# A change to a kernel

A Trainium2 kernel in raw Bass. Each change is traced through the code before it is run; then its result is given, and at the end why.

## The inputs

From the reference program:

~~~python
D_MODEL = 1024
BATCH = 1
SEQ = 1024
DEPTH = 2
N_A_LAYERS = DEPTH // 2
N_B_LAYERS = DEPTH - N_A_LAYERS
PLE_DIM = 256
CONV_WIDTH = 31
CONV_EXPAND = 2
CONV_CH = CONV_EXPAND * D_MODEL
HEAD_DIM = 64
N_HEADS = D_MODEL // HEAD_DIM
ATTN_WIDTH = N_HEADS * HEAD_DIM
DILATION_GROUPS = ((128, 1), (512, 4), (2048, 16))
N_GROUPS = len(DILATION_GROUPS)
ROPE_THETA = 500000.0
ROPE_DIM = HEAD_DIM // 4
EPS = 1e-6
NEG_INF = -1e30
kernel_name = "yoco_conformer_dilated_hybrid"
_drawn_inputs = setup_inputs
def setup_inputs(seed: int = 0) -> dict:
    key = jax.random.key(seed)
    ks = jax.random.split(key, 20)
    f32 = jnp.float32
    def nrm(k, shape, fan_in):
        return jax.random.normal(k, shape, f32) * (fan_in ** -0.5)
    def gain(k, shape):
        return 1.0 + 0.02 * jax.random.normal(k, shape, f32)
    return {
        "x": jax.random.normal(ks[0], (BATCH, SEQ, D_MODEL), f32),
        "p": jax.random.normal(ks[1], (DEPTH, BATCH, SEQ, PLE_DIM), f32),
        "norm_g": gain(ks[2], (DEPTH, D_MODEL)),
        "w_in_a": nrm(ks[3], (N_A_LAYERS, D_MODEL, 3 * CONV_CH), D_MODEL),
        "conv_w": nrm(ks[4], (N_A_LAYERS, CONV_WIDTH, CONV_CH), CONV_WIDTH),
        "conv_b": 0.02 * jax.random.normal(ks[5], (N_A_LAYERS, CONV_CH), f32),
        "ln_g": gain(ks[6], (N_A_LAYERS, CONV_CH)),
        "ln_b": 0.02 * jax.random.normal(ks[7], (N_A_LAYERS, CONV_CH), f32),
        "w_out_a": nrm(ks[8], (N_A_LAYERS, CONV_CH, D_MODEL), CONV_CH),
        "kv_norm_g": gain(ks[9], (D_MODEL,)),
        "w_kv": nrm(ks[10], (D_MODEL, 2 * ATTN_WIDTH), D_MODEL),
        "k_norm_g": gain(ks[11], (HEAD_DIM,)),
        "w_in_b": nrm(ks[12], (N_B_LAYERS, D_MODEL, (N_GROUPS + 1) * ATTN_WIDTH), D_MODEL),
        "q_norm_g": gain(ks[13], (N_B_LAYERS, N_GROUPS, HEAD_DIM)),
        "w_out_b": nrm(ks[14], (N_B_LAYERS, ATTN_WIDTH, D_MODEL), ATTN_WIDTH),
        "ple_norm_g": gain(ks[15], (DEPTH, D_MODEL)),
        "w_ple_gate": nrm(ks[16], (DEPTH, D_MODEL, D_MODEL), D_MODEL),
        "w_ple_proj": nrm(ks[17], (DEPTH, PLE_DIM, D_MODEL), PLE_DIM),
    }
def setup_inputs(seed=0):
    import zlib
    import numpy as np
    out = dict(_drawn_inputs(seed))
    spreads = {}
    factors = {'norm_g': 6.3,
     'conv_b': 4.745,
     'ln_g': 8.0,
     'ln_b': 8.0,
     'kv_norm_g': 8.0,
     'k_norm_g': 8.0,
     'q_norm_g': 8.0,
     'ple_norm_g': 8.0}
    for name, (base, spread) in spreads.items():
        noise = np.random.default_rng([zlib.crc32(name.encode()), seed]).standard_normal(out[name].shape)
        drawn = base * np.exp(spread * noise) if base else spread * noise
        out[name] = __import__('jax').numpy.asarray(drawn.astype(out[name].dtype))
    for name, factor in factors.items():
        out[name] = (out[name] * factor).astype(out[name].dtype)
    return out
~~~

## The kernel

This version passes the check below. Parts that the changes do not touch are left out, as marked.

~~~python
from contextlib import ExitStack
import numpy as np
import concourse.bass as bass
from concourse import mybir
F32 = mybir.dt.float32
F32R = mybir.dt.float32r
BF16 = mybir.dt.bfloat16
ALU = mybir.AluOpType
ACT = mybir.ActivationFunctionType
AX = mybir.AxisListType
P = 128
D = 1024
S = 1024
CH = 2 * D
TAPS = 31
HEAD = 64
ROPE = HEAD // 4
PLE = 256
GROUPS = 3
EPS = 1e-6
HALF = 512
KT = D // P
CT = CH // P
# ... lines 24 to 30 stand in the diff
B_PROJ0 = B_OUTA + 2 * KT
B_GATE0 = B_PROJ0 + 2
B_V = B_GATE0 + KT
B_K = B_V + KT
B_QG = B_K + KT
B_OUTB = B_QG + 4 * PAIRS
B_PROJ1 = B_OUTB + KT
# ... lines 38 to 42 left out
V_CB = V_KV + KT
V_LNG = V_CB + CT
V_LNB = V_LNG + CT
V_KG = V_LNB + CT
V_QG = V_KG + 1
V_CW = V_QG + GROUPS
VECS = V_CW + CT * TAPS
RES = 4
QB = S // HALF
SPAN = 128
STEPS = [(b, hh, r) for b in range(QB) for hh in range(2) for r in range(RES)]
NEAR = HALF + SPAN
FAR = 2 * SPAN
MASKS = RES * NEAR + 2 * FAR
C1 = NEAR
C2 = 2 * HALF
def build(nc, xT, pT, vecs_in, w_in, cs_in, ident_in, blk_in, hind_in, mask_in, out):
# ... lines 60 to 62 left out
    o_dram = nc.dram_tensor("o_dram", (KT * P, S), F32, kind="Internal").ap()
    h_dram = nc.dram_tensor("h_dram", (P, KT * S), F32, kind="Internal").ap()
    with ExitStack() as ctx:
        KB = 1024
# ... lines 67 to 73 left out
        H_AT, U_AT, Y_AT, W_AT, T_AT = 0, 32 * KB, 96 * KB, 160 * KB, 184 * KB
# ... lines 75 to 77 left out
        YR = at("YR", [P, CT, S], F32R, Y_AT)
# ... lines 79 to 86 left out
        ident = at("ident", [P, P], F32, t); t += 512
        ident_b = at("ident_b", [P, P], BF16, t); t += 256
        hind = at("hind", [P, 2], F32, t); t += 32
        eps_d = at("eps_d", [P, 2], F32, t); t += 32
        stat = at("stat", [P, 96], F32, t); t += 384
# ... lines 92 to 99 left out
        part = at("part", [P, 2, S], F32, H_AT + 16 * KB + 256)
# ... lines 101 to 103 left out
        sg = at("sg", [P, 2, S], F32, T2 + 6 * KB)
# ... lines 105 to 107 left out
        cos = at("cos", [P, S], F32, H_AT)
        sin = at("sin", [P, S], F32, H_AT + 4 * KB)
        raw_g = at("raw_g", [P, S], F32, H_AT + 8 * KB)
        sqr = at("sqr", [P, S], F32, H_AT + 12 * KB)
        r_k = at("r_k", [P, S], F32, H_AT + 16 * KB)
        shuf = at("shuf", [P, S], F32, H_AT + 20 * KB)
        roped = at("roped", [P, S], F32, H_AT + 24 * KB)
        obuf = at("obuf", [P, S], F32, H_AT + 28 * KB)
# ... lines 116 to 118 left out
        qbuf = at("qbuf", [P, 2, GROUPS, S], F32, U_AT + 24 * KB)
# ... lines 120 to 122 left out
        psum = ctx.enter_context(nc.psum_tensor("psum", [P, 8 * HALF], F32))
        G = [psum[:, 0:S], psum[:, S:2 * S]]
# ... lines 125 to 127 left out
        SC = psum[:, 2 * HALF:5 * HALF]
        PT = psum[:, 5 * HALF:7 * HALF]
        MISC = psum[:, 7 * HALF:8 * HALF]
        def sem(name):
            return ctx.enter_context(nc.semaphore(name))
        w_raw_in = [sem(f"w_raw_in{s}") for s in range(2)]
        w_hi_done = sem("w_hi_done")
        w_split = sem("w_split")
        zero_set = sem("zero_set")
        gemm_done = sem("gemm_done")
        c_vecs, c_x, c_misc, c_ones = sem("c_vecs"), sem("c_x"), sem("c_misc"), sem("c_ones")
        n_sq, n_root, n_rec, n_tmp, n_hi, n_lo = (sem(s) for s in ("n_sq", "n_root", "n_rec", "n_tmp", "n_hi", "n_lo"))
        stat0 = sem("stat0")
        sig_ready, glu_ready, conv_step, y_ready = (sem(s) for s in ("sig_ready", "glu_ready", "conv_step", "y_ready"))
        z_ready, z_stored, sq_ready, stat_ready = (sem(s) for s in ("z_ready", "z_stored", "sq_ready", "stat_ready"))
        sums_zero, part_first, prod_ready, part_add, sum_add, sq_add, x_back = (
            sem(s) for s in ("sums_zero", "part_first", "prod_ready", "part_add", "sum_add", "sq_add", "x_back"))
        glu_pad, mean_copied, conv_odd = sem("glu_pad"), sem("mean_copied"), sem("conv_odd")
        ln_step, ln_root, ln_rec = sem("ln_step"), sem("ln_root"), sem("ln_rec")
        z_back = [sem("z_back0"), sem("z_back1")]
        y_cent, y_norm, y_silu, yz_ready, yz_hi, yz_lo = (sem(s) for s in ("y_cent", "y_norm", "y_silu", "yz_ready", "yz_hi", "yz_lo"))
        h_mix, h_sq, h_stat = sem("h_mix"), sem("h_sq"), sem("h_stat")
        p_in, p_hi, p_lo, proj_done, pp_ready = (sem(s) for s in ("p_in", "p_hi", "p_lo", "proj_done", "pp_ready"))
        gate_sig, gate_mul, h_gate, g_sq, g_stat = (sem(s) for s in ("gate_sig", "gate_mul", "h_gate", "g_sq", "g_stat"))
        v_ready, h_stored, rope_in = (sem(s) for s in ("v_ready", "h_stored", "rope_in"))
# ... lines 153 to 161 stand in the diff
        sc_ready, sc_max, m_chain, p_ready, p_sum = (sem(s) for s in ("sc_ready", "sc_max", "m_chain", "p_ready", "p_sum"))
        pt_ready, pt_copied, o_ready, l_chain, o_tok = (sem(s) for s in ("pt_ready", "pt_copied", "o_ready", "l_chain", "o_tok"))
        ot_ready, o_gated, o_stored = sem("ot_ready"), sem("o_gated"), sem("o_stored")
        o_back, h_back, o_hi, o_lo = sem("o_back"), sem("h_back"), sem("o_hi"), sem("o_lo")
        out_done = sem("out_done")
        block = ctx.enter_context(nc.Block())
        @block.sync
        def _(sp):
            def load(n, s):
                sp.dma_start(W_raw[:, s, :], w_in[bass.ds(n * P, P), :]).then_inc(w_raw_in[s], 16)
# ... lines 172 to 179 left out
        def _(pool):
            def split(n, j, s, reuse):
                pool.wait_ge(w_raw_in[s], (j + 1) * 16)
                if reuse:
                    pool.wait_ge(gemm_done, n - 1)
                pool.tensor_tensor(zero[:, 1:2], zero[:, 0:1], zero[:, 0:1], ALU.add)
# ... lines 186 to 197 left out
            def add_products(c, par, lo, hi):
                for k in range(lo, hi):
                    pool.wait_ge(prod_ready, c * (SIDE - 1) + k)
                    if k == 1:
                        pool.wait_ge(part_first, c + 1)
                    else:
                        pool.wait_ge(part_add, c * (SIDE - 1) + (k - 1))
                    pool.tensor_tensor(part[:, par, :], part[:, par, :], prod[:, k % 2, :],
                                       ALU.add).then_inc(part_add, 1)
# ... lines 207 to 244 left out
        def _(pe):
            def block_gemm(n, slot, acc, hi, lo, tiles, start=True, stop=True, ready=None):
                pe.wait_ge(w_split, n + 1)
                last = None
                for i, (wk, xk) in enumerate(tiles):
                    if ready is not None:
                        pe.wait_ge(ready[0], ready[1] + i + 1)
                    cols = slice(wk * P, wk * P + P)
                    parts = ((W_hi, hi), (W_hi, lo), (W_lo, hi))
                    for j, (w, x) in enumerate(parts):
                        for h in range(2):
                            half = slice(h * HALF, h * HALF + HALF)
                            last = pe.matmul(acc[:, half], w[:, slot, cols], x[:, xk, half],
                                             start=start and i == 0 and j == 0,
                                             stop=stop and i == len(tiles) - 1 and j == 2)
                return last
            full = [(k, k) for k in range(KT)]
            U_hi, U_lo = U[:, 0:KT, :], U[:, KT:2 * KT, :]
            Y_hi, Y_lo = YR[:, 0:KT, :], YR[:, KT:2 * KT, :]
            def add_stat(lhsT, squares, acc, start, stop, signal):
                for h in range(2):
                    half = slice(h * HALF, h * HALF + HALF)
                    last = pe.matmul(acc[:, half], lhsT, squares[:, half], start=start, stop=stop,
# ... lines 268 to 317 left out
            def ple(layer, b_proj, b_gate, with_stat):
                done, root = layer * KT, 8 * (1 if layer == 0 else 4)
                for m in range(KT):
# ... lines 321 to 326 left out
                    last = block_gemm(b_proj + m // 4, m // 4, G[m % 2], YR[:, PK:2 * PK, :],
# ... lines 328 to 332 left out
                def gate(m, par, lead):
                    if lead:
                        pe.wait_ge(pp_ready, done + KT - 1 + par)
                    else:
                        pe.wait_ge(gate_sig, m + (done - 1))
                    block_gemm(m + b_gate, par, G[par], U_hi, U_lo, full,
                               ready=(n_lo, root) if lead and par == 0 else None).then_inc(gemm_done, 1)
# ... lines 340 to 351 left out
            def value(m, par, lead):
# ... lines 353 to 356 left out
                block_gemm(m + B_V, par, G[par], U_hi, U_lo, full,
                           ready=(n_lo, 16) if lead and par == 0 else None).then_inc(gemm_done, 1)
# ... lines 359 to 366 left out
            def key(m, par, lead):
# ... lines 368 to 371 left out
                block_gemm(m + B_K, par, G[par], U_hi, U_lo, full).then_inc(gemm_done, 1)
# ... lines 373 to 375 left out
            key(1, 1, True)
            key_stat(1)
            with pe.Fori(1, KT // 2) as i:
                for u in range(2):
                    key(i * 2 + u, u, False)
                    pe.wait_ge(k_root, i * 2 + (u - 1))
# ... lines 382 to 400 stand in the diff
                    for r in range(RES):
                        col = (b * RES + r) * 8 + g
                        last = pe.matmul(MISC[:, col:col + 5:4],
# ... lines 404 to 423 stand in the diff
                kt = kpair[rows, par, :]
                q = [qbuf[rows, par, g, b * HALF + r:b * HALF + HALF:RES] for g in range(GROUPS)]
                near = NEAR if b else HALF
                pieces = [(0, 0, HALF)] + ([(0, HALF, NEAR)] if b else [])
                last = None
                for g, lo, hi in pieces:
                    k0 = b * HALF - (SPAN if b else 0)
# ... lines 431 to 436 left out
                for g, col, m0 in ((1, C1, RES * NEAR), (2, C2, RES * NEAR + FAR)):
                    pe.matmul(SC[:, col:col + n], q[g], kt[:, r:r + RES * n - (RES - 1):RES],
                              start=True, stop=False, skip_group_check=True)
                    m1 = m0 + FAR - n
                    last = pe.matmul(SC[:, col:col + n], ident_b[:, :], masks[:, m1:m1 + n],
                                     start=False, stop=True, skip_group_check=True)
                last.then_inc(sc_ready, 1)
            def key_tiles(b):
                return (NEAR if b else HALF) // P, (2 if b else 1)
            def turn_probs(s):
                b, hh, r = STEPS[s]
                nn, nf = key_tiles(b)
                cols = [k * P for k in range(nn)] + [C1 + k * P for k in range(nf)]
                for j, col in enumerate(cols):
                    last = pe.transpose(PT[:, j * P:j * P + P], prob[:, s % 2, col:col + P], ident[:, :])
                last.then_inc(pt_ready, 1)
            def weigh_values(s):
                b, hh, r = STEPS[s]
                nn, nf = key_tiles(b)
                k0 = (3 if b else 0)
                tiles = [k0 + k for k in range(nn)] + [KT + k * RES + r for k in range(nf)]
                for j, tile in enumerate(tiles):
                    last = pe.matmul(MISC[:, 0:HEAD], probT[:, s % 2, j * P:j * P + P],
                                     vtok[:, tile, hh * HEAD:hh * HEAD + HEAD],
# ... lines 461 to 515 stand in the diff
                if g:
# ... lines 517 to 523 stand in the diff
            with pe.Fori(1, PAIRS // 2 - 1) as i:
                for u in range(2):
# ... lines 526 to 531 stand in the diff
                block_gemm(m + B_OUTB, par, G[par], U_hi, U_lo, full,
                           ready=(o_lo, 0) if lead and par == 0 else None).then_inc(gemm_done, 1)
            pe.wait_ge(o_gated, 2 * PAIRS)
            out_b(0, 0, True)
            out_b(1, 1, True)
            feature_stat(KT + 1, GLU[:, :], h_stat, True, False, h_sq)
            with pe.Fori(1, KT // 2) as i:
# ... lines 539 to 544 left out
        def _(act):
# ... lines 546 to 549 left out
            act.dma_start(ident[:, :], ident_in).then_inc(c_misc, 16)
# ... lines 551 to 553 left out
            def root(signal, src=STAT, dst=R):
                act.activation(dst[:, :], src, ACT.Sqrt, bias=eps_d[:, 0:1]).then_inc(signal, 1)
# ... lines 556 to 564 left out
            def side_products(c, par, warm):
# ... lines 566 to 568 left out
                act.activation(part[:, par, :], glu[:, par, 0:S], ACT.Identity, scale=vec(c * TAPS + V_CW),
                               bias=vec(c + V_CB)).then_inc(part_first, 1)
                for k in range(1, SIDE):
                    if k > 2:
                        act.wait_ge(part_add, c * (SIDE - 1) + (k - 2))
                    elif not (isinstance(c, int) and c == 0):
                        act.wait_ge(part_add, c * (SIDE - 1) + (k - 2))
                    act.activation(prod[:, k % 2, :], glu[:, par, k:k + S], ACT.Copy,
                                   scale=vec(c * TAPS + (V_CW + k))).then_inc(prod_ready, 1)
# ... lines 578 to 622 left out
            def ln_silu(c):
                act.wait_ge(y_norm, c + 1)
                act.activation(Y[:, c, :], Y[:, c, :], ACT.Silu, scale=vecs[:, V_LNG + c:V_LNG + c + 1] if isinstance(c, int) else vecs[:, bass.ds(c + V_LNG, 1)],
                               bias=vecs[:, V_LNB + c:V_LNB + c + 1] if isinstance(c, int) else vecs[:, bass.ds(c + V_LNB, 1)]).then_inc(y_silu, 1)
# ... lines 627 to 648 left out
            def ple(layer, instance, with_stat):
                done = layer * KT
# ... lines 651 to 690 left out
            def value(m, j, par, first):
# ... lines 692 to 696 left out
                act.dma_start(v_dram[bass.ds(m * P, P), :], v_buf[par][:, :]).then_inc(v_stored[par], 16)
# ... lines 698 to 703 left out
            act.dma_start(cos[:, :], cs_in[0]).then_inc(rope_in, 16)
            act.dma_start(sin[:, :], cs_in[1]).then_inc(rope_in, 16)
            def key(m, par, first):
                act.wait_ge(gemm_done, m + (B_K + 1))
                if not first:
                    act.wait_ge(k_chain, m * 4 - 3)
                act.activation(raw_g[:, :], G[par], ACT.Copy, scale=vecs[:, V_KG:V_KG + 1]).then_inc(k_gain, 1)
                if not first:
                    act.wait_ge(k_stat, m)
                act.activation(sqr[:, :], G[par], ACT.Square).then_inc(k_sq, 1)
# ... lines 714 to 717 left out
            def key_store(m):
                act.wait_ge(k_ready, m + 1)
                act.dma_start(k_dram[bass.ds(m * P, P), :], roped[:, :]).then_inc(k_stored, 16)
# ... lines 721 to 731 left out
            act.wait_ge(gemm_done, B_QG)
            act.dma_start(masks[:, :], mask_in).then_inc(mask_in_s, 16)
            def load_pair(pair, par):
                act.dma_start(kpair[:, par, :], k_dram[bass.ds(pair * P, P), :]).then_inc(kv_in[par], 16)
                act.dma_start(vpair[:, par, :], v_dram[bass.ds(pair * P, P), :]).then_inc(kv_in[par], 16)
            load_pair(0, 0)
            load_pair(1, 1)
            def query(pair, g, first):
                act.wait_ge(gemm_done, pair * 4 + (B_QG + g + 1))
                if not first:
                    act.wait_ge(q_chain, pair * 9 + (3 * g - 1))
# ... lines 743 to 757 stand in the diff
                nn, nf = (NEAR, FAR) if b else (HALF, SPAN)
                tile = b * RES + r
                for g, col, n in ((0, 0, nn), (1, C1, nf), (2, C2, nf)):
                    at_ = par * 48 + tile * 6 + hh * 3 + g
                    dst = col if g < 2 else C1 + FAR
                    ins = act.activation(prob[:, s % 2, dst:dst + n], SC[:, col:col + n], ACT.Exp,
                                         bias=small[:, 4:5], scale=stat[:, at_:at_ + 1],
                                         accum_out=small[:, 8 + g:9 + g])
                ins.then_inc(p_ready, 1)
            def copy_turned(pair, s):
                b, hh, r = STEPS[s]
                n = (NEAR + FAR) if b else (HALF + SPAN)
                act.wait_ge(pt_ready, pair * 16 + (s + 1))
# ... lines 771 to 804 stand in the diff
                act.dma_start(Y[:, k, :], o_dram[k * P:k * P + P, :]).then_inc(o_back, 16)
            act.dma_start(H[:, :, :].rearrange("p k s -> p (k s)"), h_dram).then_inc(h_back, 16)
            act.wait_ge(o_back, KT * 16)
            with act.Fori(0, KT) as k:
                act.activation(U[:, k, :], Y[:, k, :], ACT.Copy).then_inc(o_hi, 1)
            stream_squares(1)
# ... lines 811 to 813 left out
        def _(dve):
            dve.memset(ones_d[:, :], 1.0 / D).then_inc(c_ones, 1)
            dve.memset(ones_c[:, :], 1.0 / CH).then_inc(c_ones, 1)
            dve.memset(eps_d[:, 0:1], EPS).then_inc(c_ones, 1)
            dve.memset(eps_d[:, 1:2], EPS * HEAD).then_inc(c_ones, 1)
            dve.wait_ge(c_vecs, 16)
            dve.wait_ge(c_ones, 4)
            def vec(col):
                return vecs[:, col:col + 1] if isinstance(col, int) else vecs[:, bass.ds(col, 1)]
            def norm(instance, roots, gain, hi, lo, recip=True):
                if recip:
                    dve.wait_ge(n_root, roots)
                    dve.reciprocal(R[:, :], R[:, :]).then_inc(n_rec, 1)
# ... lines 827 to 830 left out
                def scaled(k, scratch):
                    dve.scalar_tensor_tensor(out=scratch[:, :], in0=H[:, k, :], scalar=vec(k + gain), in1=R[:, :],
                                             op0=ALU.mult, op1=ALU.mult).then_inc(n_tmp, 1)
# ... lines 834 to 927 left out
            def residual(layer, n0, per):
                if layer == 0:
                    dve.wait_ge(x_back, 16)
                with dve.Fori(0, KT // 2) as i:
                    for u in range(2):
                        dve.wait_ge(gemm_done, i * (2 * per) + (n0 + (u + 1) * per))
                        dve.tensor_tensor(H[:, i * 2 + u, :], H[:, i * 2 + u, :], G[u], ALU.add).then_inc(h_mix, 1)
            def ple(layer, instance):
                done = layer * KT
# ... lines 937 to 941 left out
                def gate(m, first):
                    dve.wait_ge(gate_sig, m + (done + 1))
                    if not first:
                        dve.wait_ge(h_gate, m + done)
                    dve.tensor_tensor(TMP[:, :], SIG[:, :], Y[:, m + KT, :], ALU.mult).then_inc(gate_mul, 1)
                    dve.wait_ge(gate_mul, m + (done + 1))
                    dve.tensor_tensor(H[:, m, :], H[:, m, :], TMP[:, :], ALU.add).then_inc(h_gate, 1)
# ... lines 949 to 955 left out
            turn = list(range(ROPE // 2, ROPE)) + list(range(ROPE // 2)) + list(range(ROPE, 32))
            def key(m, first):
                dve.wait_ge(k_root, m + 1)
                dve.wait_ge(k_gain, m + 1)
                dve.reciprocal(r_k[:, :], r_k[:, :]).then_inc(k_rec, 1)
# ... lines 961 to 963 left out
                dve.tensor_tensor(raw_g2[:, :], raw_g[:, :], r_k[:, :], ALU.mult).then_inc(k_chain, 1)
# ... lines 965 to 967 left out
                dve.tensor_tensor(roped[:, :], raw_g2[:, :], cos[:, :], ALU.mult).then_inc(k_chain, 1)
                dve.stream_shuffle(shuf[:, :], raw_g2[:, :], turn).then_inc(k_chain, 1)
                dve.wait_ge(k_chain, m * 4 + 3)
                dve.tensor_tensor(shuf[:, :], shuf[:, :], sin[:, :], ALU.mult).then_inc(k_chain, 1)
                dve.wait_ge(k_chain, m * 4 + 4)
                dve.tensor_tensor(roped[:, :], roped[:, :], shuf[:, :], ALU.add).then_inc(k_ready, 1)
            raw_g2 = obuf
            dve.wait_ge(c_misc, 48)
            dve.tensor_copy(ident_b[:, :], ident[:, :]).then_inc(c_ones, 1)
            dve.wait_ge(rope_in, 32)
# ... lines 978 to 1002 stand in the diff
                dve.wait_ge(sc_ready, pair * 16 + (s + 1))
                if s > 0 or not first:
                    dve.wait_ge(p_ready, pair * 16 + s)
                nn, nf = (NEAR, FAR) if b else (HALF, SPAN)
                dve.tensor_reduce(small[:, 0:1], SC[:, 0:nn], AX.X, ALU.max).then_inc(m_chain, 1)
                far = SC[:, C1:C1 + 2 * (C2 - C1)].rearrange("p (g n) -> p g n", g=2)[:, :, 0:nf]
                dve.tensor_reduce(small[:, 1:3], far, AX.X, ALU.max).then_inc(m_chain, 1)
                dve.wait_ge(m_chain, pair * 48 + (3 * s + 2))
                at_ = par * 48 + (b * RES + r) * 6 + hh * 3
# ... lines 1012 to 1021 stand in the diff
                dve.wait_ge(l_chain, pair * 32 + (2 * s + 1))
                dve.reciprocal(lsum[:, s % 2:s % 2 + 1], lsum[:, s % 2:s % 2 + 1]).then_inc(l_chain, 1)
            def output(pair, s):
                b, hh, r = STEPS[s]
                dve.wait_ge(o_ready, pair * 16 + (s + 1))
                dve.wait_ge(l_chain, pair * 32 + (2 * s + 2))
                dve.tensor_scalar(otok[:, b * RES + r, hh * HEAD:hh * HEAD + HEAD], MISC[:, 0:HEAD],
                                  lsum[:, s % 2:s % 2 + 1], None, ALU.mult).then_inc(o_tok, 1)
            def gated(pair, par, b, first):
                dve.wait_ge(ot_ready, pair * 2 + (b + 1))
                if b == 0 and not first:
                    dve.wait_ge(o_stored, pair * 16)
                half = slice(b * HALF, b * HALF + HALF)
# ... lines 1035 to 1062 stand in the diff
                for u in range(2):
# ... lines 1064 to 1069 stand in the diff
            dve.wait_ge(h_back, 16)
            residual(1, B_OUTB, 1)
            ple(1, 4)
def ARENA_BASE(nc, size):
    return nc.sbuf_base - size
def kernel(x, p, norm_g, w_in_a, conv_w, conv_b, ln_g, ln_b, w_out_a, kv_norm_g, w_kv, k_norm_g,
           w_in_b, q_norm_g, w_out_b, ple_norm_g, w_ple_gate, w_ple_proj):
# ... lines 1077 to 1080 left out
    def cols(w, n0):
        return w[:, n0:n0 + P].reshape(-1, P, P).transpose(1, 0, 2).reshape(P, -1)
    def proj_blocks(w):
        return [np.concatenate([cols(w, (4 * j + m) * P) for m in range(4)], axis=1) for j in range(2)]
# ... lines 1085 to 1090 left out
    for c in range(CT):
        blocks += [cols(wa, part * CH + c * P) for part in range(3)]
    for m in range(KT):
        blocks += [cols(woa[0:D], m * P), cols(woa[D:CH], m * P)]
    blocks += proj_blocks(w_ple_proj[0])
    blocks += [cols(w_ple_gate[0], m * P) for m in range(KT)]
    blocks += [cols(w_kv, D + m * P) for m in range(KT)]
    blocks += [cols(w_kv, m * P) for m in range(KT)]
    for i in range(PAIRS):
        blocks += [cols(wb, g * D + i * P) for g in range(4)]
    blocks += [cols(wob, m * P) for m in range(KT)]
    blocks += proj_blocks(w_ple_proj[1])
    blocks += [cols(w_ple_gate[1], m * P) for m in range(KT)]
    w_all = np.concatenate(blocks, axis=0)
    def tiles(v):
        return v.reshape(-1, P).T
    vecs = np.concatenate([
        tiles(norm_g), tiles(ple_norm_g), tiles(kv_norm_g), tiles(conv_b), tiles(ln_g), tiles(ln_b),
# ... lines 1109 to 1116 left out
        for part in range(2):
# ... lines 1118 to 1120 left out
    ident = np.eye(P, dtype=f)
# ... lines 1122 to 1146 left out
~~~

## The check

Each version is built for the chip and then run in the instruction-level simulator with its race detector on. The run must end, and the outputs must be finite and agree with the reference within bounds. A version can fail by a data race, a semaphore race, a deadlock, NaN or inf, wrong values, a read of memory that it has not written, or a refusal by the build. The simulator fills memory that was never written with NaN and refuses most reads of bytes that still belong to an earlier tile.

## Change 1, to the kernel above

~~~diff
--- before.py
+++ after.py
@@ -24,7 +24,7 @@
 PK = PLE // P
 PAIRS = KT
 PAD = TAPS - 1
-SIDE = 7
+SIDE = 5
 MAIN = TAPS - SIDE
 B_ABZ = 0
 B_OUTA = B_ABZ + 3 * CT
@@ -153,9 +153,9 @@
         v_stored = [sem("v_stored0"), sem("v_stored1")]
         k_gain, k_sq, k_stat, k_root, k_rec, k_chain, k_ready, k_stored = (
             sem(s) for s in ("k_gain", "k_sq", "k_stat", "k_root", "k_rec", "k_chain", "k_ready", "k_stored"))
-        q_gain, q_sq, q_stat, q_root, q_rec, q_chain, q_ready = (
-            sem(s) for s in ("q_gain", "q_sq", "q_stat", "q_root", "q_rec", "q_chain", "q_ready"))
-        gate_ready = sem("gate_ready")
+        q_gain, q_sq, q_stat, q_kept, q_root, q_rec, q_chain, q_ready = (
+            sem(s) for s in ("q_gain", "q_sq", "q_stat", "q_kept", "q_root", "q_rec", "q_chain", "q_ready"))
+        gate_exp, gate_chain, gate_ready = sem("gate_exp"), sem("gate_chain"), sem("gate_ready")
         kv_in = [sem("kv_in0"), sem("kv_in1")]
         mask_in_s = sem("mask_in_s")
         v_turned, v_tok = sem("v_turned"), sem("v_tok")
@@ -382,19 +382,17 @@
                     key_stat(i * 2 + u)
             pe.wait_ge(k_root, KT - 1)
             key_stat(KT)
-            def project(pair, g, steps):
-                n = pair * 4 + (B_QG + g)
-                for part in steps:
-                    if part == 0:
-                        pe.wait_ge(q_sq, q_evac_before(pair, g))
-                        if g == 0:
-                            pe.wait_ge(gate_ready, pair) if not isinstance(pair, int) or pair > 0 else None
-                    tiles = [(k, k) for k in range(2 * part, 2 * part + 2)]
-                    last = block_gemm(n, g % 2, G[0], Y_hi, Y_lo, tiles, start=part == 0, stop=part == 3)
-                    if part == 3:
-                        last.then_inc(gemm_done, 1)
-            def q_evac_before(pair, g):
-                return pair * GROUPS + g
+            def project(pair, g, part):
+                if part == 0:
+                    if g:
+                        pe.wait_ge(q_sq, pair * GROUPS + g)
+                    elif not (isinstance(pair, int) and pair == 0):
+                        pe.wait_ge(gate_ready, pair)
+                tiles = [(k, k) for k in range(2 * part, 2 * part + 2)]
+                last = block_gemm(pair * 4 + (B_QG + g), g % 2, G[0], Y_hi, Y_lo, tiles,
+                                  start=part == 0, stop=part == 3)
+                if part == 3:
+                    last.then_inc(gemm_done, 1)
             def query_stats(pair, g):
                 pe.wait_ge(q_sq, pair * GROUPS + (g + 1))
                 for b in range(QB):
@@ -404,20 +402,16 @@
                                          sqr[:, b * HALF + r:b * HALF + HALF:RES], hind[:, :],
                                          start=True, stop=True, skip_group_check=True)
                 last.then_inc(q_stat, 1)
-            def turn_values(pair, par):
+            def turn_values(pair, par, rnd):
                 vt = vpair[:, par, :]
-                for rnd in range(4):
-                    bank = PT[:, (rnd % 2) * HALF:(rnd % 2) * HALF + HALF]
-                    if rnd >= 2:
-                        pe.wait_ge(v_tok, pair * 4 + (rnd - 1))
-                    for k in range(4):
-                        if rnd < 2:
-                            src = vt[:, (rnd * 4 + k) * P:(rnd * 4 + k + 1) * P]
-                        else:
-                            b = rnd - 2
-                            src = vt[:, b * HALF + k:b * HALF + HALF:RES]
-                        last = pe.transpose(bank[:, k * P:k * P + P], src, ident[:, :])
-                    last.then_inc(v_turned, 1)
+                bank = (PT[:, 0:HALF], PT[:, HALF:2 * HALF], MISC, PT[:, 0:HALF])[rnd]
+                for k in range(4):
+                    if rnd < 2:
+                        src = vt[:, (rnd * 4 + k) * P:(rnd * 4 + k + 1) * P]
+                    else:
+                        src = vt[:, (rnd - 2) * HALF + k:(rnd - 2) * HALF + HALF:RES]
+                    last = pe.transpose(bank[:, k * P:k * P + P], src, ident[:, :])
+                last.then_inc(v_turned, 1)
             def scores(pair, par, s):
                 b, hh, r = STEPS[s]
                 rows = slice(hh * HEAD, hh * HEAD + HEAD)
@@ -461,55 +455,72 @@
                                      start=j == 0, stop=j == len(tiles) - 1)
                 last.then_inc(o_ready, 1)
             def turn_output(pair, b):
-                pe.wait_ge(o_tok, pair * 16 + (b + 1) * 8)
                 for r in range(RES):
                     last = pe.transpose(MISC[:, r:HALF:RES], otok[:, b * RES + r, :], ident[:, :])
                 last.then_inc(ot_ready, 1)
             def attend(pair, par, first, project_next):
-                pe.wait_ge(kv_in[par], (pair + (2 - par)) * 16)
-                if not first:
-                    pe.wait_ge(pt_copied, pair * 16)
-                turn_values(pair, par)
-                pe.wait_ge(v_tok, pair * 4 + 4)
-                pe.wait_ge(q_ready, pair * GROUPS + GROUPS)
+                done = pair * 16
                 for s in range(16):
-                    b, hh, r = STEPS[s]
+                    if s == 0:
+                        pe.wait_ge(kv_in[par], (pair + (2 - par)) * 16)
+                        pe.wait_ge(q_ready, pair * GROUPS + GROUPS)
                     if s > 0 or not first:
-                        pe.wait_ge(p_ready, pair * 16 + s)
+                        pe.wait_ge(p_ready, done + s)
                     scores(pair, par, s)
-                    if s > 0:
-                        pe.wait_ge(p_sum, pair * 16 + s)
-                        if s > 1:
-                            pe.wait_ge(pt_copied, pair * 16 + (s - 1))
-                        turn_probs(s - 1)
-                    if project_next:
-                        project(pair + 1, s // 4, [s % 4])
-                    if s > 0:
-                        pe.wait_ge(pt_copied, pair * 16 + s)
-                        misc_free(pair, s - 1, first)
-                        weigh_values(s - 1)
-                    if project_next and s % 4 == 0 and s > 0:
-                        pe.wait_ge(o_tok, pair * 16 + s)
-                        query_stats_in(pair + 1, s // 4 - 1)
-                    if s == 8:
+                    if s == 2:
+                        if not first:
+                            pe.wait_ge(v_tok, pair * 4 + 3)
+                            turn_output(pair - 1, 1)
+                            pe.wait_ge(o_gated, pair * 2)
+                        pe.wait_ge(v_tok, pair * 4 + 4)
+                    if s >= 2 or not first:
+                        pe.wait_ge(pt_copied, done + (s - 1))
+                        if s - 2 > 0 or not first:
+                            pe.wait_ge(o_tok, done + (s - 2))
+                        if s == 11:
+                            pe.wait_ge(o_gated, pair * 2 + 1)
+                        if project_next and s in (6, 10, 14):
+                            pe.wait_ge(q_kept, pair * GROUPS + (GROUPS + (s - 2) // 4))
+                        weigh_values((s - 2) % 16)
+                    if s == 1:
+                        if not first:
+                            pe.wait_ge(pt_copied, done)
+                        turn_values(pair, par, 0)
+                        turn_values(pair, par, 1)
+                        if not first:
+                            pe.wait_ge(o_tok, done)
+                        turn_values(pair, par, 2)
+                        if project_next:
+                            project(pair + 1, 0, 1)
+                        pe.wait_ge(v_tok, pair * 4 + 1)
+                        turn_values(pair, par, 3)
+                        pe.wait_ge(v_tok, pair * 4 + 4)
+                    if s >= 1 or not first:
+                        pe.wait_ge(p_sum, done + s)
+                        if s > 1 or not first:
+                            pe.wait_ge(pt_copied, done + (s - 1))
+                        turn_probs((s - 1) % 16)
+                    if s == 10:
+                        pe.wait_ge(o_tok, done + 8)
+                        pe.wait_ge(o_tok, done + 9)
                         turn_output(pair, 0)
-                pe.wait_ge(p_sum, pair * 16 + 16)
-                pe.wait_ge(pt_copied, pair * 16 + 15)
+                    if project_next and s != 1:
+                        project(pair + 1, s // 4, s % 4)
+                    if project_next and s in (5, 9, 13):
+                        pe.wait_ge(o_tok, done + (s - 1))
+                        query_stats(pair + 1, (s - 5) // 4)
+            def finish_attention(pair):
+                done = pair * 16
+                pe.wait_ge(o_tok, done + 14)
+                weigh_values(14)
+                pe.wait_ge(p_sum, done + 16)
+                pe.wait_ge(pt_copied, done + 15)
                 turn_probs(15)
-                pe.wait_ge(pt_copied, pair * 16 + 16)
-                misc_free(pair, 15, first)
+                pe.wait_ge(pt_copied, done + 16)
+                pe.wait_ge(o_tok, done + 15)
                 weigh_values(15)
+                pe.wait_ge(o_tok, done + 16)
                 turn_output(pair, 1)
-            def misc_free(pair, s, first):
-                if s > 0:
-                    pe.wait_ge(o_tok, pair * 16 + s)
-                elif not first:
-                    pe.wait_ge(o_gated, pair * 2)
-                if s == 8:
-                    pe.wait_ge(o_gated, pair * 2 + 1)
-            def query_stats_in(pair, g):
-                query_stats(pair, g)
-                pe.wait_ge(q_root, pair * GROUPS + (g + 1))
             pe.wait_ge(k_sq, KT)
             pe.wait_ge(n_lo, 32)
             for g in range(4):
@@ -517,7 +528,9 @@
                     pe.wait_ge(q_sq, g)
                 block_gemm(B_QG + g, g % 2, G[0], Y_hi, Y_lo, full).then_inc(gemm_done, 1)
                 if g < GROUPS:
-                    query_stats_in(0, g)
+                    if g:
+                        pe.wait_ge(q_kept, g)
+                    query_stats(0, g)
             pe.wait_ge(mask_in_s, 16)
             attend(0, 0, True, True)
             attend(1, 1, False, True)
@@ -526,6 +539,7 @@
                     attend(i * 2 + u, u, False, True)
             attend(PAIRS - 2, 0, False, True)
             attend(PAIRS - 1, 1, False, False)
+            finish_attention(PAIRS - 1)
             def out_b(m, par, lead):
                 if not lead:
                     pe.wait_ge(h_mix, m + (KT - 1))
@@ -743,15 +757,13 @@
                     act.wait_ge(q_stat, pair * GROUPS + g)
                 act.activation(raw_g[:, :], G[0], ACT.Copy, scale=vecs[:, V_QG + g:V_QG + g + 1]).then_inc(q_gain, 1)
                 act.activation(sqr[:, :], G[0], ACT.Square).then_inc(q_sq, 1)
-            def query_root(pair, par, g):
-                act.wait_ge(q_stat, pair * GROUPS + (g + 1))
-                cols = stat[:, par * 48:par * 48 + 48].rearrange("p (t h g) -> p t h g", h=2, g=GROUPS)
-                src = MISC[:, 0:64].rearrange("p (t h g) -> p t h g", h=2, g=4)
-                act.activation(cols[:, :, :, g], src[:, :, :, g], ACT.Sqrt,
-                               bias=eps_d[:, 1:2]).then_inc(q_root, 1)
-            def gate_silu(pair, par):
+            def query_root(pair, par):
+                act.wait_ge(q_kept, pair * GROUPS + GROUPS)
+                cols = stat[:, par * 48:par * 48 + 48]
+                act.activation(cols, cols, ACT.Sqrt, bias=eps_d[:, 1:2]).then_inc(q_root, 1)
+            def gate_part(pair, par):
                 act.wait_ge(gemm_done, pair * 4 + (B_QG + 4))
-                act.activation(sg[:, par, :], G[0], ACT.Silu).then_inc(gate_ready, 1)
+                act.activation(sg[:, par, :], G[0], ACT.Exp, scale=-1.0).then_inc(gate_exp, 1)
             def exps(pair, par, s):
                 b, hh, r = STEPS[s]
                 act.wait_ge(sc_max, pair * 16 + (s + 1))
@@ -771,34 +783,38 @@
                 act.activation(probT[:, s % 2, 0:n], PT[:, 0:n], ACT.Copy).then_inc(pt_copied, 1)
             for g in range(GROUPS):
                 query(0, g, g == 0)
-                query_root(0, 0, g)
-            gate_silu(0, 0)
+            query_root(0, 0)
+            gate_part(0, 0)
             act.wait_ge(mask_in_s, 16)
-            def attend(pair, par, project_next, load_next):
+            def attend(pair, par, first, project_next, load_next):
                 for s in range(16):
                     exps(pair, par, s)
                     if s > 0:
                         copy_turned(pair, s - 1)
-                    if project_next:
-                        if s % 4 == 3 and s < 15:
-                            query(pair + 1, s // 4, False)
-                        if s % 4 == 0 and s > 0:
-                            query_root(pair + 1, 1 - par, s // 4 - 1)
+                    elif not first:
+                        copy_turned(pair - 1, 15)
+                    if project_next and s in (4, 8, 12):
+                        query(pair + 1, s // 4 - 1, False)
+                    if s == 5 and not first:
+                        act.wait_ge(o_gated, pair * 2)
+                        act.dma_start(o_dram[bass.ds((pair - 1) * P, P), :], obuf[:, :]).then_inc(o_stored, 16)
+                        if load_next:
+                            load_pair(pair + 1, 1 - par)
+                if project_next:
+                    gate_part(pair + 1, 1 - par)
+                    query_root(pair + 1, 1 - par)
+            def finish_attention(pair):
                 copy_turned(pair, 15)
-                if project_next:
-                    gate_silu(pair + 1, 1 - par)
-                for b in range(QB):
-                    act.wait_ge(o_gated, pair * 2 + (b + 1))
+                act.wait_ge(o_gated, pair * 2 + 2)
                 act.dma_start(o_dram[bass.ds(pair * P, P), :], obuf[:, :]).then_inc(o_stored, 16)
-                if load_next:
-                    load_pair(pair + 2, par)
-            attend(0, 0, True, True)
-            attend(1, 1, True, True)
+            attend(0, 0, True, True, True)
+            attend(1, 1, False, True, True)
             with act.Fori(1, PAIRS // 2 - 1) as i:
                 for u in range(2):
-                    attend(i * 2 + u, u, True, True)
-            attend(PAIRS - 2, 0, True, False)
-            attend(PAIRS - 1, 1, False, False)
+                    attend(i * 2 + u, u, False, True, True)
+            attend(PAIRS - 2, 0, False, True, True)
+            attend(PAIRS - 1, 1, False, False, False)
+            finish_attention(PAIRS - 1)
             act.wait_ge(o_stored, PAIRS * 16)
             act.wait_ge(gemm_done, B_OUTB)
             for k in range(KT):
@@ -978,25 +994,41 @@
             key(0, True)
             with dve.Fori(1, KT) as m:
                 key(m, False)
-            def query(pair, par, g, first):
-                dve.wait_ge(q_gain, pair * GROUPS + (g + 1))
+            def query(pair, par, g, part, first):
                 q = qbuf[:, par, g, :]
-                if not first:
-                    dve.wait_ge(q_ready, pair * GROUPS + g)
-                dve.tensor_tensor(q, raw_g[:, :], cos[:, :], ALU.mult).then_inc(q_chain, 1)
-                dve.stream_shuffle(shuf[:, :], raw_g[:, :], turn).then_inc(q_chain, 1)
-                dve.wait_ge(q_chain, pair * 9 + (3 * g + 2))
-                dve.tensor_tensor(shuf[:, :], shuf[:, :], sin[:, :], ALU.mult).then_inc(q_chain, 1)
-                dve.wait_ge(q_chain, pair * 9 + (3 * g + 3))
-                dve.tensor_tensor(q, q, shuf[:, :], ALU.add).then_inc(q_ready, 1)
+                if part == 0:
+                    dve.wait_ge(q_gain, pair * GROUPS + (g + 1))
+                    if not first:
+                        dve.wait_ge(q_ready, pair * GROUPS + g)
+                    dve.tensor_tensor(q, raw_g[:, :], cos[:, :], ALU.mult).then_inc(q_chain, 1)
+                elif part == 1:
+                    dve.stream_shuffle(shuf[:, :], raw_g[:, :], turn).then_inc(q_chain, 1)
+                elif part == 2:
+                    dve.wait_ge(q_chain, pair * 9 + (3 * g + 2))
+                    dve.tensor_tensor(shuf[:, :], shuf[:, :], sin[:, :], ALU.mult).then_inc(q_chain, 1)
+                else:
+                    dve.wait_ge(q_chain, pair * 9 + (3 * g + 3))
+                    dve.tensor_tensor(q, q, shuf[:, :], ALU.add).then_inc(q_ready, 1)
+            def keep_stats(pair, par, g):
+                dve.wait_ge(q_stat, pair * GROUPS + (g + 1))
+                cols = stat[:, par * 48:par * 48 + 48].rearrange("p (t h g) -> p t h g", h=2, g=GROUPS)
+                src = MISC[:, 0:64].rearrange("p (t h g) -> p t h g", h=2, g=4)
+                dve.tensor_copy(cols[:, :, :, g], src[:, :, :, g]).then_inc(q_kept, 1)
+            def gate_rest(pair, par):
+                dve.wait_ge(gate_exp, pair + 1)
+                dve.tensor_scalar(sg[:, par, :], sg[:, par, :], 1.0, None, ALU.add).then_inc(gate_chain, 1)
+                dve.wait_ge(gate_chain, pair * 2 + 1)
+                dve.reciprocal(sg[:, par, :], sg[:, par, :]).then_inc(gate_chain, 1)
+                dve.wait_ge(gate_chain, pair * 2 + 2)
+                dve.tensor_tensor(sg[:, par, :], G[0], sg[:, par, :], ALU.mult).then_inc(gate_ready, 1)
             def query_scale(pair, par):
-                dve.wait_ge(q_root, pair * GROUPS + GROUPS)
+                dve.wait_ge(q_root, pair + 1)
                 cols = stat[:, par * 48:par * 48 + 48]
                 dve.reciprocal(cols, cols).then_inc(q_rec, 1)
             def values(pair):
                 for rnd in range(4):
                     dve.wait_ge(v_turned, pair * 4 + (rnd + 1))
-                    bank = PT[:, (rnd % 2) * HALF:(rnd % 2) * HALF + HALF]
+                    bank = (PT[:, 0:HALF], PT[:, HALF:2 * HALF], MISC, PT[:, 0:HALF])[rnd]
                     dve.tensor_copy(vtok[:, 4 * rnd:4 * rnd + 4, :].rearrange("p t n -> p (t n)"), bank).then_inc(v_tok, 1)
             def maxima(pair, par, s, first):
                 b, hh, r = STEPS[s]
@@ -1012,10 +1044,12 @@
                 dve.tensor_tensor(small[:, 0:3], small[:, 0:3], stat[:, at_:at_ + 3], ALU.mult).then_inc(m_chain, 1)
                 dve.wait_ge(m_chain, pair * 48 + (3 * s + 3))
                 dve.tensor_reduce(small[:, 4:5], small[:, 0:3], AX.X, ALU.max, negate=True).then_inc(sc_max, 1)
-            def add_far(pair, s):
+            def add_far(pair, s, first):
                 b, hh, r = STEPS[s]
                 nf = FAR if b else SPAN
                 dve.wait_ge(p_ready, pair * 16 + (s + 1))
+                if s > 1 or not first:
+                    dve.wait_ge(o_tok, pair * 16 + (s - 1))
                 dve.tensor_reduce(lsum[:, s % 2:s % 2 + 1], small[:, 8:11], AX.X, ALU.add).then_inc(l_chain, 1)
                 dve.tensor_tensor(prob[:, s % 2, C1:C1 + nf], prob[:, s % 2, C1:C1 + nf],
                                   prob[:, s % 2, C1 + FAR:C1 + FAR + nf], ALU.add).then_inc(p_sum, 1)
@@ -1035,28 +1069,38 @@
                 dve.tensor_tensor(obuf[:, half], MISC, sg[:, par, half], ALU.mult).then_inc(o_gated, 1)
             dve.wait_ge(k_stored, KT * 16)
             for g in range(GROUPS):
-                query(0, 0, g, g == 0)
+                for q_part in range(4):
+                    query(0, 0, g, q_part, g == 0)
+                keep_stats(0, 0, g)
             query_scale(0, 0)
+            gate_rest(0, 0)
             dve.wait_ge(q_rec, 1)
-            dve.wait_ge(gate_ready, 1)
             def attend(pair, par, first, project_next):
-                values(pair)
-                if not first:
-                    dve.wait_ge(gate_ready, pair + 1)
                 for s in range(16):
                     maxima(pair, par, s, first)
-                    if s > 0:
-                        output(pair, s - 1)
-                    add_far(pair, s)
-                    if s == 8:
+                    if s >= 2:
+                        output(pair, s - 2)
+                    elif not first:
+                        output(pair - 1, 14 + s)
+                    add_far(pair, s, first)
+                    if s == 1:
+                        values(pair)
+                    if s == 2 and not first:
+                        gated(pair - 1, 1 - par, 1, False)
+                    if s == 10:
                         gated(pair, par, 0, first)
-                    if project_next and s % 4 == 0 and s > 0:
-                        query(pair + 1, 1 - par, s // 4 - 1, False)
-                output(pair, 15)
-                gated(pair, par, 1, first)
+                    if project_next and s >= 4:
+                        query(pair + 1, 1 - par, s // 4 - 1, s % 4, False)
+                    if project_next and s in (5, 9, 13):
+                        keep_stats(pair + 1, 1 - par, (s - 5) // 4)
                 if project_next:
+                    gate_rest(pair + 1, 1 - par)
                     query_scale(pair + 1, 1 - par)
                     dve.wait_ge(q_rec, pair + 2)
+            def finish_attention(pair, par):
+                output(pair, 14)
+                output(pair, 15)
+                gated(pair, par, 1, False)
             attend(0, 0, True, True)
             attend(1, 1, False, True)
             with dve.Fori(1, PAIRS // 2 - 1) as i:
@@ -1064,6 +1108,7 @@
                     attend(i * 2 + u, u, False, True)
             attend(PAIRS - 2, 0, False, True)
             attend(PAIRS - 1, 1, False, False)
+            finish_attention(PAIRS - 1, 1)
             with dve.Fori(0, KT) as k:
                 dve.wait_ge(o_hi, k + 1)
                 dve.tensor_tensor(U[:, k + KT, :], Y[:, k, :], U[:, k, :].bitcast(F32), ALU.subtract).then_inc(o_lo, 1)
~~~

### Trace

**Step 1: hunks in order.**
- `SIDE` 7→5, so `MAIN` 24→26. This affects conv tap counts, `prod`, `part`, `part_add`, `prod_ready`.
- New semaphores `q_kept`, `gate_exp`, `gate_chain`.
- PE `project` takes one part and has changed waits. It writes G[0], banks 0-1.
- PE `turn_values` does one round per call. Round 2 goes to MISC (bank 7), the others to PT (banks 5-6).
- PE `attend` puts `weigh_values` two steps behind `scores`. The tail of a pair moves into the next pair, and `turn_output(pair - 1, 1)` now sits at s == 2. `finish_attention` is added.
- PE prologue: `q_kept` replaces `q_root`.
- ACT: one Sqrt in place on `stat`, an Exp into `sg`, and stores and loads moved to s == 5.
- DVE: `query` in four parts, new `keep_stats` and `gate_rest`, the lagged `output`, `gated(pair - 1, ..., 1)` moved to s == 2, and `finish_attention`.

**Step 2: SIDE.** For c = 0, k runs 1..4. ACT waits `part_add` at `c * (SIDE - 1) + (k - 2)`: k = 3 waits 1 and k = 4 waits 2, so a `prod` slot is reused only after its reader. For c = 1, k = 1 waits 3 and k = 2 waits 4. `add_products` waits `prod_ready` at c*4 + k, with the same stride. The calls giving `lo, hi` and the DVE main-tap chain are left out, so nothing is concluded about them.

**Step 3: gate.** ACT writes `sg = exp(-G[0])`. DVE waits `gate_exp` at pair + 1, adds 1, waits `gate_chain` at 2·pair + 1, takes the reciprocal, waits 2·pair + 2, then multiplies by G[0]. That is x/(1+exp(-x)), the Silu it replaces. Could exp overflow? With gains near 6.3 and weights scaled by fan-in, x has a spread of about 6.3. The fp32 limit is near 88, fourteen spreads away, so no. The last operation has one PSUM input (G[0]) and one SBUF input. The Trainium skill's PSUM page allows at most one PSUM tensor input on VectorE, so it is legal. G[0] is next overwritten by `project(pair + 1, 0, 0)`, which waits `gate_ready`.

**Step 4: query statistics.** `keep_stats` reads MISC after `q_stat` and increments `q_kept`. In pair 0 at s = 5, PE waits `o_tok` 4, the `output` of step 3, whose `weigh_values(3)` was issued earlier in the same s = 5. It then writes MISC. At s = 6 it waits `q_kept` 3 + 1 = 4 before `weigh_values(4)`. The prologue yields three counts, and `keep_stats(1, ..., 0)` yields the fourth. The wait is met by exactly that event. The `stat` half being written belongs to 1 - par, while the running pair reads par.

**Step 5: pair 0 by hand, for progress.**
- s = 0: `scores(0)`, then `project(1, 0, 0)` with `gate_ready` ≥ 1, given by `gate_rest(0, 0)` before DVE's `attend`.
- s = 1: `scores(1)` after `p_ready` 1. Rounds 0, 1 and 2 are issued, then `v_tok` 1, round 3, `v_tok` 4. DVE reaches `values(0)` after `maxima(1)` and `add_far(1)`, which need `p_ready` 2. ACT issues `exps(1)` before waiting on `pt_ready`, so this moves. `turn_probs(0)` follows.
- s = 2: `first` is true, so in the `s == 2` block only `v_tok` 4 is waited. `weigh_values(0)` gives `o_ready` 1, and DVE's `output(0, 0)` at s = 2 waits 1. It passes.
- s = 10: `weigh_values(8)` gives `o_ready` 9. DVE runs `output(0, 8)`, giving `o_tok` 9. PE waits `o_tok` 9, then runs `turn_output(0, 0)`. DVE's `gated` runs after its `output(0, 8)` and gives `o_gated` 1. PE's s = 11 wait on `o_gated` 1 is met.
- s = 15: `weigh_values(13)` gives `o_ready` 14, and `project(1, 3, 3)` ends the gate block. ACT leaves the loop with `copy_turned(0, 14)`, then `gate_part(1, 1)`. `query_root` has its `q_kept` 6 from s = 13.

Pair 0 completes its loop.

**Step 6: pair 1, s = 0 and 1.** `done` = 16.
- s = 0: PE `scores(0)` after `p_ready` 16. It waits `pt_copied` 15 and `o_tok` 14, runs `weigh_values(14)` for `o_ready` 15, then `turn_probs(15)`. DVE `output(0, 14)` gives `o_tok` 15. ACT copies step 15, `pt_copied` 16.
- s = 1: PE waits `pt_copied` 16 and `o_tok` 15, and `weigh_values(15)` gives `o_ready` 16. Before round 2 it waits `o_tok` 16. DVE at s = 1 runs `output(0, 15)` before `values(1)`, so `o_tok` 16 arrives, then `v_tok` 8. These steps move too.

**Step 7: pair 1, s = 2. Do PE and DVE agree on the order of the half-gate and the first new output?**
PE, in queue order: `scores(2)`, `v_tok` ≥ 7, `turn_output(0, 1)` (giving `ot_ready` 2), then `pe.wait_ge(o_gated, pair * 2)`, i.e. ≥ 2, and only afterwards `weigh_values(0)`, which would bring `o_ready` from 16 to 17.

DVE, in queue order at s = 2: `maxima(2)`, then `output(pair, s - 2)` = `output(1, 0)`, whose first line is `dve.wait_ge(o_ready, pair * 16 + (s + 1))`, i.e. ≥ 17. Then `add_far(2)`. Only afterwards comes `if s == 2 and not first: gated(pair - 1, 1 - par, 1, False)`, the increment that brings `o_gated` from 1 to 2.

Can another increment meet either wait? `o_gated` is incremented in `gated`: one count for (0, 0), and the next is (0, 1), which lies behind the blocked `output`. `o_ready` gets its increment in `weigh_values`: 14 in pair 0, two in pair 1 at s = 0 and 1, total 16. The 17th lies behind the blocked PE wait. Waits on one engine's stream hold everything behind them.

So PE waits for `o_gated` 2 from DVE, and DVE waits for `o_ready` 17 from PE. This is a closed cycle, independent of timing. ACT does not break it: its `o_gated` wait at s == 5 is later and only consumes.

**Step 8: remaining places.** `load_pair(pair + 1, 1 - par)` at s == 5 would follow the last reader of that half. `probT` slot (s - 1) % 2 is rewritten only after `turn_probs(s - 1)`, which follows `weigh_values(s - 3)` on PE. The Trainium skill's TensorE page says matmuls start and complete in program order. `lsum` reuse is guarded by the new `o_tok` wait in `add_far`. No earlier race appears in the printed lines.

**Step 9: weighing.** The cycle in pair 1 at s = 2 is certain on every schedule and is reached because pair 0 and the start of pair 1 run through. The left-out convolution calls are the only place where something else could come first. The forecast is that the run stops in the second attention pair with PE and DVE waiting on each other.

Verdict before the run: it deadlocks (chance of passing: 3 in 100).

### Result

The version deadlocked.

~~~text
DeadlockException: Deadlock detected!
simulate(): machine quiescent with 20 timeline(s) still parked — deadlock:
  Core 0: PE waits for DVE, DVE waits for PE.
  The program has branches, so an instruction said to be still to come may never run.
  Core 0: PE is stuck at I-3394 (EventSemaphore, just before kernel.py:453): o_gated (Sem199) is 1 and must
~~~

## Trying a fix

Step 7 found this fault. The message's `o_gated` at 1 is PE's wait for 2 in pair 1 at s == 2; the required number is cut off. DVE must run the late `gated(pair - 1, 1 - par, 1, False)` before `output(pair, 0)`. Separately, `finish_attention` waits `pt_copied` only after `weigh_values(14)` reads that copy.

~~~diff
--- before.py
+++ after.py
@@ -512,8 +512,8 @@
             def finish_attention(pair):
                 done = pair * 16
+                pe.wait_ge(pt_copied, done + 15)
                 pe.wait_ge(o_tok, done + 14)
                 weigh_values(14)
                 pe.wait_ge(p_sum, done + 16)
-                pe.wait_ge(pt_copied, done + 15)
                 turn_probs(15)
                 pe.wait_ge(pt_copied, done + 16)
@@ -1079,4 +1079,6 @@
                 for s in range(16):
                     maxima(pair, par, s, first)
+                    if s == 2 and not first:
+                        gated(pair - 1, 1 - par, 1, False)
                     if s >= 2:
                         output(pair, s - 2)
@@ -1086,6 +1088,4 @@
                     if s == 1:
                         values(pair)
-                    if s == 2 and not first:
-                        gated(pair - 1, 1 - par, 1, False)
                     if s == 10:
                         gated(pair, par, 0, first)
~~~

PE's `turn_output(pair - 1, 1)` precedes its `o_gated` wait, so DVE now meets `ot_ready` 2, raises `o_gated` to 2, and PE can give `o_ready` 17. The hoisted `pt_copied` wait needs only ACT's `copy_turned(14)`, issued at s == 15, and adds no cycle. All counts stay the same. The remaining risk is a race in later pairs or in left-out convolution lines affected by `SIDE`; the printed waits cover the reuse of `MISC`, `probT`, `sg` and `obuf`. Chance of passing: 84 in 100.

The patched version passed the check.

The run confirms that the cycle is gone and that every pair, with the tail, ends with correct values; the patched version was not run on a chip. The patch cures the fault. DVE's `output(pair, 0)` and `add_far` of that step now stand behind the half-gate. PE's own queue demands that order for `output(pair, 0)`, and `add_far` of step 2 waits for the `o_tok` of that output. The `pt_copied` hunk restores a needed order, but no run tested it alone. The printed code shows no other place to mend.

## Why change 1 failed

A wait holds everything behind it in its engine's stream, so two engines that each wait for an increment behind the other's wait never move. The rule comes from the code. In the starting kernel `gated(pair, par, 1, first)` followed `output(pair, 15)` inside the same pair, before any `output` of the next. A chip would hang too: the Trainium skill's page on debugging hangs lists unsatisfiable semaphore waits as a cause.

The trace in hindsight. Step 7 decided it, and its counts hold on recount. Steps 5 and 6, which carry the run to that point, agree with the reported value.

One fault was passed over. In `finish_attention`, `weigh_values(14)` follows only `pe.wait_ge(o_tok, done + 14)`, while `pe.wait_ge(pt_copied, done + 15)` comes later, so the read of `probT` for step 14 is not ordered after ACT's copy. It lies after the deadlock, so the failing run never reached it, and the patched version orders it without a run having shown it.

Step 2 left the callers of `add_products` and the DVE tap chain open, as left out; the patched version passed with `SIDE` at 5.

To carry over. When the tail of one pair is moved into the next pair's loop on two engines, write both queues for that step side by side and check that the moved increment comes before any wait whose producer, on the other engine, is held behind a wait for that increment.
